# A change to a kernel

A Trainium2 kernel in raw Bass. Each change is traced through the code before it is run; then its result is given, and at the end why.

## The inputs

From the reference program:

~~~python
D_MODEL = 1024
BATCH = 1
SEQ = 512
DEPTH = 1
D_MIX = D_MODEL
D_A = D_MIX // 2
D_B = D_MIX - D_A
CHUNK = 128
H_A = 4
HD_A = D_A // H_A
H_B = 4
HD_B = D_B // H_B
CONV_W = 31
D_FF = 4 * D_MODEL
IN_COLS = 2 * D_A + 2 * D_B
EPS = 1e-6
HEAD_DIM = 64
DSA_HEADS = 8
DIFF_HEADS = 4
DIFF_DIM = 64
IDX_HEADS = 8
IDX_DIM = 64
TOPK_MAX = 256
D_FF_2 = 4 * D_MODEL
ROPE_THETA = 10000.0
Q_BLOCK = 128
NEG = -1e30
DSA_W = DSA_HEADS * HEAD_DIM
DIFF_W = DIFF_HEADS * 2 * DIFF_DIM
MIX_W = DSA_W + DIFF_W
IN_SIZES = (DSA_W, DSA_W, DSA_W,
            IDX_HEADS * IDX_DIM, IDX_DIM, IDX_HEADS,
            DIFF_W, DIFF_W, DIFF_W)
IN_COLS_2 = int(sum(IN_SIZES))
SPLIT_POINTS = tuple(int(v) for v in np.cumsum(IN_SIZES)[:-1])
f32 = jnp.float32
_drawn_inputs = setup_inputs
def setup_inputs(seed=0):
    out = dict(first_inputs(seed))
    for name, value in second_inputs(seed + 1).items():
        if name != "x":
            out[name + "_2"] = value
    return out
def setup_inputs(seed=0):
    import zlib
    import numpy as np
    out = dict(_drawn_inputs(seed))
    spreads = {}
    factors = {'sgu_ln_g': 9.54,
     'sgu_ln_b': 23.607,
     'conv_ln_b': 3.391,
     'g_post_mix_2': 3.989,
     'g_pre_mlp_2': 12.617,
     'g_post_mlp_2': 45.136,
     'g_diff_sub_2': 12.129,
     'lambda_q1_2': 43.528,
     'lambda_k1_2': 200.0,
     'lambda_q2_2': 2.781,
     'sgu_b': 3.059}
    for name, (base, spread) in spreads.items():
        noise = np.random.default_rng([zlib.crc32(name.encode()), seed]).standard_normal(out[name].shape)
        drawn = base * np.exp(spread * noise) if base else spread * noise
        out[name] = __import__('jax').numpy.asarray(drawn.astype(out[name].dtype))
    for name, factor in factors.items():
        out[name] = (out[name] * factor).astype(out[name].dtype)
    return out
~~~

## The kernel

This version passes the check below. Parts that the changes do not touch are left out, as marked.

~~~python
from contextlib import ExitStack
import math
import numpy as np
import concourse.bass as bass
from concourse import mybir
F32 = mybir.dt.float32
F32R = mybir.dt.float32r
ALU = mybir.AluOpType
ACT = mybir.ActivationFunctionType
P = 128
D = 1024
S = 512
KT = D // P
TB = S // P
FF = 4 * D
FT = FF // P
FH = FT // 2
# ... lines 18 to 23 stand in the diff
DIFF_HEADS = 4
EPS = 1e-6
NEG = -1e30
# ... lines 27 to 29 left out
ATT_SCALE = 64 ** -0.5
SLOTS = 4
WARM_MIDDLE = 3
POOL_TILES = 2
C_GLU = 0
C_V = C_GLU + 8
C_U = C_V + 4
C_OUT1 = C_U + 4
# ... lines 38 to 48 left out
E_V, E_U, E_OUT1 = 8, 12, 16
# ... lines 50 to 63 left out
PIECES = {20: 2, 21: 2, 24: 2, 27: 2, 30: 2, 31: 2, 32: 2}
# ... lines 65 to 75 left out
def pieces_at(n):
    if n < min(PIECES):
        return range(0)
    first = sum(PIECES.get(m, 3) for m in range(min(PIECES), n))
# ... lines 80 to 98 left out
def build(nc, a):
    ctx = ExitStack()
    with ctx:
# ... lines 102 to 104 left out
        def at(name, shape, dt, offset):
            return nc.alloc_sbuf_tensor_at(name, shape, dt, offset=offset)
        def sb(name, shape, dt=F32):
            offset = place[0]
            place[0] += size(shape) + (-size(shape)) % 32
            return at(name, shape, dt, offset)
        def sem(name):
            return ctx.enter_context(nc.semaphore(name))
        x = sb("x", [P, KT, S])
        xh = sb("xh", [P, KT, S], F32R)
        xl = sb("xl", [P, KT, S], F32R)
        raw = [sb(f"raw{i}", [P, 1024]) for i in range(SLOTS)]
        wh = [sb(f"wh{i}", [P, 1024], F32R) for i in range(SLOTS)]
        wl = [sb(f"wl{i}", [P, 1024], F32R) for i in range(SLOTS)]
        uh_at = place[0]
        uh = sb("uh", [P, FH, S], F32R)
        ul_at = place[0]
# ... lines 122 to 128 stand in the diff
        cols = sb("cols", [P, NCOLS])
        rb = sb("rb", [P, S])
        ss = sb("ss", [P, S])
        sq = [sb(f"sq{i}", [P, S]) for i in range(2)]
        sd = sb("sd", [P, 8])
        rn = sb("rn", [P, 8])
        rn1 = sb("rn1", [P, TB])
        fgp = sb("fgp", [P, KT])
        tmp = [sb(f"tmp{i}", [P, S]) for i in range(4)]
        tmb = [sb(f"tmb{i}", [P, S]) for i in range(4)]
        ss2 = tmp[2]
# ... lines 140 to 145 stand in the diff
        sums0 = sb("sums0", [P, DIFF_TILES])
        scaled_eps = sb("scaled_eps", [P, DIFF_TILES])
        diff_gain = sb("diff_gain", [P, 1])
        nlam = sb("nlam", [P, 8])
        behind = place[0]
# ... lines 151 to 158 stand in the diff
        rows = at("rows", [P, NROWS], F32, behind)
        mix_shift = at("mix_shift", [P, 4, P], F32, behind + 4 * NROWS)
        gpad = at("gpad", [P, 4, PAD + S], F32, behind + 7296)
        qi = at("qi", [P, 4, S], F32, uh_at)
        ka = at("ka", [P, 4, S], F32, uh_at)
        qd = at("qd", [P, 4, S], F32, uh_at + 8192)
        kd = at("kd", [P, 4, S], F32, uh_at + 16384)
        qa = at("qa", [P, 4, S], F32, uh_at + 24576)
        va = at("va", [P, TB, 512], F32, ul_at)
# ... lines 168 to 186 left out
        bank = [ctx.enter_context(nc.psum_tensor(f"bank{i}", [P, S], F32)) for i in range(8)]
        NB = bank[7]
        xg_bank = [bank[4], bank[5]]
        sq_bank = [bank[6], bank[3]]
        conv_acc = [bank[5], bank[6]]
# ... lines 192 to 196 left out
        x_loaded = [sem(f"x_loaded{k}") for k in range(KT)]
        half_loaded, gain1_loaded = sem("half_loaded"), sem("gain1_loaded")
        cols_loaded, rows_loaded, sguw_loaded, tables_loaded = (
            sem("cols_loaded"), sem("rows_loaded"), sem("sguw_loaded"), sem("tables_loaded"))
        raw_loaded = [sem(f"raw_loaded{i}") for i in range(SLOTS)]
        high_ready, split_ready, chunk_done = sem("high_ready"), sem("split_ready"), sem("chunk_done")
        slot_open = sem("slot_open")
        half_high, half_split = sem("half_high"), sem("half_split")
        consts_ready, table_loaded, sguw_masked = sem("consts_ready"), sem("table_loaded"), sem("sguw_masked")
        sums_done, sd_ready, rn_ready, bc_done, bc_used = (
            sem("sums_done"), sem("sd_ready"), sem("rn_ready"), sem("bc_done"), sem("bc_used"))
        xh_ready, xl_ready, sq_ready, sq_added = sem("xh_ready"), sem("xl_ready"), sem("sq_ready"), sem("sq_added")
        xg_ready, x1_ready, part_done, conv_pool = sem("xg_ready"), sem("x1_ready"), sem("part_done"), sem("conv_pool")
        x1_kept, tap_ready, first_even_done = sem("x1_kept"), sem("tap_ready"), sem("first_even_done")
# ... lines 211 to 218 stand in the diff
            sem("mix_sums"), sem("mix_shifts"), sem("mixed"), sem("mix_shifted"), sem("mix_used"))
        mixa_high, mixa_low, mixb_high, mixb_low = (
            sem("mixa_high"), sem("mixa_low"), sem("mixb_high"), sem("mixb_low"))
        square_ready, uh_ready, ul_ready = sem("square_ready"), sem("uh_ready"), sem("ul_ready")
        natural_done, even_out_done = sem("natural_done"), sem("even_out_done")
        gain_ready, second_mean, lam_dots, x3_ready = (
            sem("gain_ready"), sem("second_mean"), sem("lam_dots"), sem("x3_ready"))
        tables_scaled, rope_step, rope_ready = sem("tables_scaled"), sem("rope_step"), sem("rope_ready")
        rope_moved = [sem("rope_moved_even"), sem("rope_moved_odd")]
        ki_ready, ki_moved, wi_transposed, wnat_ready = (
            sem("ki_ready"), sem("ki_moved"), sem("wi_transposed"), sem("wnat_ready"))
        logit_done, relu_out, score_step, top_step = (
            sem("logit_done"), sem("relu_out"), sem("score_step"), sem("top_step"))
        scores_done, shifted, exp_done, probs_ready, turned, pT_ready, pv_done, o_kept = (
            sem("scores_done"), sem("shifted"), sem("exp_done"), sem("probs_ready"), sem("turned"),
            sem("pT_ready"), sem("pv_done"), sem("o_kept"))
        lam_exp, eps_scaled = sem("lam_exp"), sem("eps_scaled")
        ym_gained, y_scaled, y_gained, x4_ready, x4_kept = (
            sem("ym_gained"), sem("y_scaled"), sem("y_gained"), sem("x4_ready"), sem("x4_kept"))
# ... lines 238 to 240 left out
        def col(name, k, n=1):
            return cols[:, COLS[name] + k:COLS[name] + k + n]
        block = ctx.enter_context(nc.Block())
        @block.sync
        def _(sp):
# ... lines 246 to 297 left out
                    store(vector_tiles + j, 1)
            sp.wait_ge(stored, 16 * 2 * KT)
        @block.gpsimd
# ... lines 301 to 312 stand in the diff
            nc.gpsimd.memset(inv[:, 0:1], 1.0 / D).then_inc(consts_ready, 1)
            nc.gpsimd.memset(inv[:, 1:2], 1.0 / P).then_inc(consts_ready, 1)
            nc.gpsimd.memset(eps[:], EPS).then_inc(consts_ready, 1)
            nc.gpsimd.memset(gpad[:, :, 0:PAD], 0.0).then_inc(consts_ready, 1)
            def high(c):
                nc.gpsimd.tensor_scalar(wh[c][:], raw[c][:], 1.0, 1.0, ALU.mult, ALU.mult).then_inc(high_ready, 1)
# ... lines 319 to 330 left out
            nc.gpsimd.tensor_scalar(wh[0][:, 512:], raw[0][:, 512:], 1.0, 1.0, ALU.mult, ALU.mult).then_inc(high_ready, 1)
# ... lines 332 to 341 left out
            nc.gpsimd.affine_select(out=sguw[:], in_=sguw[:], compare_op=ALU.is_ge, fill=0.0, base=0,
                                    pattern=[[0, 4], [1, P]], channel_multiplier=-1).then_inc(sguw_masked, 1)
# ... lines 344 to 428 left out
        def _(pe):
            mm = nc.tensor.matmul
# ... lines 431 to 434 left out
            def chunk_transposed(s, out, mh, ml, operand=None, tiles0=0, start=True, stop=True, hooks={}):
                for k in range(8):
                    if operand is not None:
                        pe.wait_ge(operand[0], operand[1] + k + 1)
                    ks = slice(k * P, k * P + P)
                    last = three(out, wh[s][:, ks], wl[s][:, ks], mh[:, tiles0 + k], ml[:, tiles0 + k],
                                 start and k == 0, stop and k == 7)
                    if k in hooks:
                        hooks[k]()
                last.then_inc(chunk_done, 1)
            def group_natural(n0, b0, before, between=()):
                for j in range(4):
                    s = (n0 + j) % SLOTS
                    pe.wait_ge(split_ready, n0 + j + 1)
                    for t in range(TB):
                        out = bank[(b0 + t) % 4][:]
                        ts = slice(t * P, t * P + P)
                        if j == 0:
                            pe.wait_ge(evacuated, before + t + 1)
                        for kk in range(2):
                            k = 2 * j + kk
                            ws = slice(kk * 512, kk * 512 + 512)
                            mm(out, xh[:, k, ts], wh[s][:, ws], start=k == 0, stop=False)
                            mm(out, xh[:, k, ts], wl[s][:, ws], start=False, stop=False)
                            last = mm(out, xl[:, k, ts], wh[s][:, ws], start=False, stop=k == 7)
                        if j == 3 and t < 3:
                            last.then_inc(natural_done, 1)
                    last.then_inc(chunk_done, 1)
                    for stage in between[j:j + 1]:
                        stage()
            def several(n0, banks, tiles0, between=None, evacuated_before=None, lag=0):
                for turn in range(8 + lag * (len(banks) - 1)):
# ... lines 467 to 481 left out
                    for c, b in enumerate(banks):
# ... lines 483 to 488 left out
                        if k == 7:
                            last.then_inc(chunk_done, 1)
                    if between is not None:
                        between(turn)
            def norm_sums(i, src, which, ready, count, src2=None):
                if i >= 1:
                    pe.wait_ge(bc_used, i)
                pe.wait_ge(ready, count)
                for t in range(TB):
                    last = mm(NB[:, t:t + 1], src[:, t * P:t * P + P], inv[:, which:which + 1],
                              start=True, stop=True)
                if src2 is not None:
# ... lines 501 to 514 stand in the diff
                    last = mm(NB[:, at + t:at + t + 1], sq[h % 2][:, t * P:t * P + P], inv[:, 1:2],
                              start=False, stop=t == TB - 1)
                last.then_inc(sums_done, 1)
            def norm_sums_last(i, count):
                pe.wait_ge(bc_used, i)
                mm(NB[:], ident[:], eps[:, 0:1].to_broadcast([P, S]), start=True, stop=False)
                mean = inv[:, 0:1].to_broadcast([P, P])
                pe.wait_ge(sq_added, count - 1)
                for t in range(TB):
                    mm(NB[:, t * P:t * P + P], ss[:, t * P:t * P + P], mean, start=False, stop=False)
                pe.wait_ge(sq_ready, count)
                for t in range(TB):
                    last = mm(NB[:, t * P:t * P + P], sq[1][:, t * P:t * P + P], mean, start=False, stop=t == TB - 1)
                last.then_inc(sums_done, 1)
            def spread(out, r):
                for t in range(TB):
                    last = nc.tensor.transpose(out[:, t * P:t * P + P], r[:, t:t + 1].to_broadcast([P, P]), ident[:])
                return last
# ... lines 533 to 548 stand in the diff
                pe.wait_ge(evacuated, E_U + h + 1)
                for c in range(TB):
                    last = mm(bank[h][:, c * P:c * P + P], vg[:, c, h * P:h * P + P], sguw[:, h],
                              start=True, stop=True)
                last.then_inc(mixed, 1)
            def mix_weight_sums():
# ... lines 555 to 567 stand in the diff
            pe.wait_ge(split_ready, 4)
            chunk_transposed(3, bank[3][:], xh, xl, hooks={1: lambda: norm_spread(0)})
            for n in range(C_GLU + 4, C_V):
                pe.wait_ge(split_ready, n + 1)
                pe.wait_ge(evacuated, n - 3)
# ... lines 573 to 588 stand in the diff
                    pe.wait_ge(split_ready, n + 1)
                if o < 4:
                    pe.wait_ge(mixa_low, o + 1)
                else:
                    pe.wait_ge(evacuated, E_OUT1 + o - 3)
                for k in range(4):
                    pe.wait_ge(mixa_high, k + 1)
                    ws = slice(k * 256 + o % 2 * P, k * 256 + o % 2 * P + P)
                    mm(bank[o % 4][:], wh[n % SLOTS][:, ws], uh[:, k], start=k == 0, stop=False)
                    mm(bank[o % 4][:], wl[n % SLOTS][:, ws], uh[:, k], start=False, stop=False)
                for k in range(4):
                    pe.wait_ge(mixa_low, k + 1)
                    ws = slice(k * 256 + o % 2 * P, k * 256 + o % 2 * P + P)
                    last = mm(bank[o % 4][:], wh[n % SLOTS][:, ws], ul[:, k], start=False, stop=k == 3)
                last.then_inc(chunk_done if o % 2 else first_even_done, 1)
            def out1_heads(o, ks):
                for k in ks:
                    c, i = divmod(3 * o + k, 8)
                    n = C_OUT1 + 4 + c
                    pe.wait_ge(split_ready, n + 1)
                    if k == 0:
                        pe.wait_ge(evacuated, E_OUT1 + o + 5)
                    pe.wait_ge(mixb_low, k + 1)
                    ws = slice(i * P, i * P + P)
                    last = three(bank[o % 4][:], wh[n % SLOTS][:, ws], wl[n % SLOTS][:, ws],
                                 uh[:, 4 + k], ul[:, 4 + k], k == 0, k == 2)
                    if 3 * o + k in (5, 15, 23):
                        last.then_inc(chunk_done, 1)
                    elif k == 2:
                        last.then_inc(part_done, 1)
            def out1_last(o):
                n = C_OUT1 + 7
# ... lines 621 to 627 left out
                ws = slice(o * P, o * P + P)
                last = three(bank[X1_BANKS[o % 4]][:], wh[n % SLOTS][:, ws], wl[n % SLOTS][:, ws], uh[:, 7], ul[:, 7],
                             True, True)
# ... lines 631 to 654 stand in the diff
            def feed_forward(c0, e0, down0, xl0, ul0, i, squares, together, between=None):
                for h in range(2):
                    up0 = c0 + 2 * FH * h
                    first = 0
                    if h == 0:
                        first = 1
                        several(up0, range(together), xl0, between, evacuated_before=e0 - 4)
# ... lines 662 to 664 left out
                        for c in range(together, 4):
# ... lines 666 to 669 left out
                            chunk_transposed((up0 + c) % SLOTS, bank[c][:], xh, xl,
                                             hooks=norms if c == together else {})
# ... lines 672 to 895 left out
            for i in range(2):
                cs = token_half[i]
                for c in range(2):
# ... lines 899 to 903 left out
                    for k in range(8):
# ... lines 905 to 907 left out
                        if k == 7 and i == 1:
                            last.then_inc(chunk_done, 1)
# ... lines 910 to 915 left out
                        if i == 1 and c == 0 and k == 6:
                            pe.wait_ge(rn_ready, 15)
                            half_spread(half_bank[0], 0).then_inc(bc_done, 1)
            half_sums_first(1)
            half_sums_last(1)
            pe.wait_ge(rn_ready, 16)
            half_spread(half_bank[1], 1).then_inc(bc_done, 1)
            half_spread(bank[2], 1).then_inc(last_spread, 1)
        @block.scalar
        def _(act):
# ... lines 926 to 942 stand in the diff
                if i >= 2:
                    act.wait_ge(sq_added, i - 1)
# ... lines 945 to 951 stand in the diff
                if k >= 2:
                    act.wait_ge(xl_ready, k - 1)
                A(xg_bank[k % 2][:], x[:, k], ACT.Copy, scale=col("norm1", k)).then_inc(xg_ready, 1)
            for k in range(KT):
                if k >= 2:
                    act.wait_ge(sq_added, k - 1)
                A(sq_bank[k % 2][:], x[:, k], ACT.Square).then_inc(sq_ready, 1)
# ... lines 959 to 962 left out
            norm_sd(0)
            norm_rb(0, rb)
# ... lines 965 to 985 stand in the diff
            def u_gelu(j):
                act.wait_ge(evacuated, E_U + j + 1)
                A(ug[:, j], tmp[j % 2][:], ACT.Gelu).then_inc(u_ready, 1)
            def v_gelu(t):
                if t < 3:
                    act.wait_ge(natural_done, t + 1)
                else:
                    act.wait_ge(chunk_done, C_V + 4)
                A(vg[:, t], bank[t][:], ACT.Gelu, scale=rn1[:, t:t + 1]).then_inc(evacuated, 1)
            def a_high(h):
                act.wait_ge(mix_used, h + 1)
# ... lines 997 to 1027 stand in the diff
                act.wait_ge(x1_ready, k + 1)
                A(xh[:, k], x1_bank[k % 4][:], ACT.Copy, scale=col("norm2", k)).then_inc(xh_ready, 1)
                A(x[:, k], x1_bank[k % 4][:], ACT.Copy).then_inc(x1_kept, 1)
                act.wait_ge(x1_kept, k + 1)
                square(x[:, k])
            norm_sd(5)
# ... lines 1034 to 1036 left out
            def hidden(e0, u0):
                for h in range(2):
                    with act.Fori(0, FH // 4) as r:
                        for c in range(4):
# ... lines 1041 to 1043 left out
                            A(tmb[c][:], tmp[c][:], ACT.Square).then_inc(square_ready, 1)
# ... lines 1045 to 1103 left out
            def exp(n):
                diff, h, tb = tile_of(n)
                N = (tb + 1) * P
                for e in range(2):
                    slot = 2 * (n % 3) + e
                    act.wait_ge(shifted, 2 * n + e + 1)
                    total = sums0[:, n:n + 1] if diff and e == 0 else soft[:, 8 + slot:9 + slot]
# ... lines 1111 to 1220 left out
        def _(dve):
            V = nc.vector
            chain = [0]
            def link(ins):
                chain[0] += 1
                ins.then_inc(dve_chain, 1)
                dve.wait_ge(dve_chain, chain[0])
            def mul(out, p, q):
                return V.tensor_tensor(out, p, q, ALU.mult)
            squares = [0]
            lows = [0]
            def add_square(acc, first, out=None):
                i = squares[0]
                dve.wait_ge(sq_ready, i + 1)
                if first:
                    V.tensor_copy(acc[:], sq[i % 2][:]).then_inc(sq_added, 1)
                else:
                    dve.wait_ge(sq_added, i)
                    V.tensor_tensor((acc if out is None else out)[:], acc[:], sq[i % 2][:], ALU.add).then_inc(sq_added, 1)
                squares[0] += 1
            def low_part(k, src, gain):
                dve.wait_ge(xh_ready, lows[0] + 1)
                V.scalar_tensor_tensor(out=xl[:, k], in0=src, scalar=gain, in1=xh[:, k].bitcast(F32),
                                       op0=ALU.mult, op1=ALU.subtract).then_inc(xl_ready, 1)
                lows[0] += 1
            def low_of(k, src):
                dve.wait_ge(xh_ready, lows[0] + 1)
                V.tensor_tensor(xl[:, k], src, xh[:, k].bitcast(F32), ALU.subtract).then_inc(xl_ready, 1)
                lows[0] += 1
            def norm_factor(i, keep=None):
# ... lines 1251 to 1261 stand in the diff
                V.tensor_tensor(xl[:, k], xg_bank[k % 2][:], xh[:, k].bitcast(F32), ALU.subtract).then_inc(xl_ready, 1)
            lows[0] += KT
            for k in range(KT):
# ... lines 1265 to 1267 left out
                else:
                    dve.wait_ge(sq_added, k)
                    V.tensor_tensor(ss[:], sq_bank[k % 2][:], ss[:], ALU.add).then_inc(sq_added, 1)
# ... lines 1271 to 1273 left out
            dve.wait_ge(bc_used, 1)
            def value(j):
                dve.wait_ge(chunk_done, C_GLU + 2 * j + 1)
                mul(gpad[:, j, PAD:], bank[(2 * j) % 4][:], rb[:]).then_inc(evacuated, 1)
            def gate(j):
                dve.wait_ge(chunk_done, C_GLU + 2 * j + 2)
                mul(tmp[j][:], bank[(2 * j + 1) % 4][:], rb[:]).then_inc(evacuated, 1)
            def glu(j):
# ... lines 1282 to 1310 stand in the diff
                if j >= 2:
                    dve.wait_ge(u_ready, j - 1)
# ... lines 1313 to 1323 stand in the diff
                V.tensor_tensor(ul[:, 4 + h], bank[4][:], uh[:, 4 + h].bitcast(F32), ALU.subtract
                                ).then_inc(mixb_low, 1)
            def v_moments(t):
                dve.wait_ge(evacuated, E_V + t + 1)
                link(V.bn_stats(stats[:, t, 0:6], vg[:, t]))
                V.bn_aggr(mvs[:, t, 0:2], stats[:, t, 0:6]).then_inc(v_stats, 1)
            def v_factors():
# ... lines 1331 to 1333 left out
                V.tensor_scalar(mvs[:, :, 4:5], mvs[:, :, 5:6], -1.0, None, ALU.mult).then_inc(v_factor, 1)
# ... lines 1335 to 1342 left out
            def shifted_mix(h):
                dve.wait_ge(mixed, h + 1)
                dve.wait_ge(mix_shifts, 4)
                out = bank[h][:].rearrange("p (a b) -> p a b", a=TB)
                V.scalar_tensor_tensor(out=out, in0=out, scalar=col("sgu_g", h),
                                       in1=mix_shift[:, h].unsqueeze(1).to_broadcast([P, TB, P]),
                                       op0=ALU.mult, op1=ALU.add).then_inc(mix_shifted, 1)
            def gated(h):
                dve.wait_ge(mix_shifted, h + 1)
                dve.wait_ge(u_ready, h + 1)
                mul(bank[h][:], bank[h][:], ug[:, h]).then_inc(mix_used, 1)
# ... lines 1354 to 1356 left out
            def out1_first(k):
                if k % 2:
                    dve.wait_ge(chunk_done, C_OUT1 + k // 2 + 1)
                else:
                    dve.wait_ge(first_even_done, k // 2 + 1)
                V.tensor_tensor(x[:, k], bank[k % 4][:], x[:, k], ALU.add).then_inc(evacuated, 1)
            def out1_heads(k):
                if k == 1:
                    dve.wait_ge(chunk_done, C_OUT1 + 5)
                elif k == 7:
                    dve.wait_ge(chunk_done, C_OUT1 + 7)
                else:
                    dve.wait_ge(part_done, k + 1 - (k > 1))
                dve.wait_ge(evacuated, E_OUT1 + KT)
                V.tensor_tensor(x[:, k], bank[k % 4][:], x[:, k], ALU.add).then_inc(evacuated, 1)
            def out1_last(k):
                if k == 7:
                    dve.wait_ge(chunk_done, C_OUT1 + 8)
                else:
                    dve.wait_ge(part_done, 6 + k + 1)
                if k == 0:
                    dve.wait_ge(evacuated, E_OUT1 + 2 * KT)
                out = x1_bank[k % 4][:]
                V.tensor_tensor(out, out, x[:, k], ALU.add).then_inc(x1_ready, 1)
            value(0)
            gate(0)
            value(1)
            glu(0)
            conv(3)
            gate(1)
            conv(6)
            value(2)
            conv(7)
            gate(2)
            conv(7)
            value(3)
# ... lines 1393 to 1410 stand in the diff
            gated(0)
            conv(1)
# ... lines 1413 to 1424 stand in the diff
            shifted_mix(3)
            gated_low(2)
# ... lines 1427 to 1459 stand in the diff
            out1_heads(7)
            def x1_low(k):
                dve.wait_ge(x1_kept, k + 1)
                low_part(k, x1_bank[k % 4][:], col("norm2", k))
            def x1_square(k):
                i = squares[0]
                dve.wait_ge(sq_ready, i + 1)
                if k == 0:
                    V.tensor_copy(NB[:], sq[i % 2][:]).then_inc(sq_added, 1)
                else:
                    dve.wait_ge(sq_added, i)
                    V.tensor_tensor(NB[:] if k < KT - 1 else ss[:], sq[i % 2][:], NB[:], ALU.add).then_inc(sq_added, 1)
# ... lines 1472 to 1574 left out
            def index_scores(i0):
                for i in range(i0, i0 + 4):
# ... lines 1577 to 1583 left out
                    else:
                        dve.wait_ge(score_step, i)
                        ins = V.scalar_tensor_tensor(out=work[:, tb, 0:N], in0=relus[i % 4][:, 0:N], scalar=w,
# ... lines 1587 to 1635 left out
            def shift(n):
# ... lines 1637 to 1641 left out
                for e in range(2):
                    slot = 2 * (n % 3) + e
                    dve.wait_ge(scores_done, 2 * n + e + 1)
                    V.tensor_tensor_reduce(out=probs[slot][:, 0:N], in0=bank[4 + e][:, 0:N], in1=m,
                                           scale=-ATT_SCALE, scalar=3e38, op0=ALU.add, op1=ALU.min,
                                           accum_out=soft[:, slot:slot + 1]).then_inc(shifted, 1)
            def normalise(n):
# ... lines 1649 to 1655 left out
                if diff:
                    dve.wait_ge(exp_done, 2 * n + 2)
                    total = sums0[:, n:n + 1]
# ... lines 1659 to 1819 left out
def kernel(**inputs):
# ... lines 1821 to 1842 left out
    at = np.cumsum([0, 512, 512, 512, 512, 64, 8, 512, 512, 512])
# ... lines 1844 to 1879 left out
~~~

## The check

Each version is built for the chip and then run in the instruction-level simulator with its race detector on. The run must end, and the outputs must be finite and agree with the reference within bounds. A version can fail by a data race, a semaphore race, a deadlock, NaN or inf, wrong values, a read of memory that it has not written, or a refusal by the build. The simulator fills memory that was never written with NaN and refuses most reads of bytes that still belong to an earlier tile.

## Change 1, to the kernel above

~~~diff
--- before.py
+++ after.py
@@ -18,6 +18,7 @@
 TAPS = 31
 PAD = TAPS - 1
 POOL_TAPS = 10
+HEAD_NORMS = 4
 HEADS = 8
 HD = 64
 TOPK = 128
@@ -122,7 +123,6 @@
         ul = sb("ul", [P, FH, S], F32R)
         ident = sb("ident", [P, P])
         ones = sb("ones", [P, P])
-        center = sb("center", [P, P])
         mask = sb("mask", [P, S])
         inv = sb("inv", [P, 2])
         eps = sb("eps", [P, TB])
@@ -140,6 +140,8 @@
         rb2 = ss
         mvs = sb("mvs", [P, TB, 8])
         stats = sb("stats", [P, TB, 8])
+        head_mv = sb("head_mv", [P, TB, 8])
+        head_stats = sb("head_stats", [P, TB, 8])
         max8 = sb("max8", [P, 3, 8])
         wnat = sb("wnat", [P, TB, 32])
         soft = sb("soft", [P, 32])
@@ -151,8 +153,7 @@
         half = FH // 2 * S * 4
         ug = at("ug", [P, 4, S], F32, uh_at + half)
         vg = at("vg", [P, TB, 512], F32, uh_at + half + 8192)
-        conv_a = at("conv_a", [P, 2, S], F32, ul_at + half)
-        conv_o = at("conv_o", [P, 2, S], F32, ul_at + half + 4096)
+        conv_s = at("conv_s", [P, 2, S], F32, ul_at + half)
         cm = at("cm", [P, 2, S], F32, ul_at + half + 8192)
         sguw = at("sguw", [P, 4, P], F32, ul_at + half + 12288)
         conv_p = at("conv_p", [P, S], F32, ul_at + half + 14336)
@@ -211,8 +212,11 @@
         evacuated, down_out = sem("evacuated"), sem("down_out")
         dve_chain = sem("dve_chain")
         sig_ready, glu_ready, conv_step = sem("sig_ready"), sem("glu_ready"), sem("conv_step")
-        centered, cm_ready, head_sq, silu_ready = (
-            sem("centered"), sem("cm_ready"), sem("head_sq"), sem("silu_ready"))
+        first_taps, conv_summed, head_turned, head_counted, head_moments, head_std, head_factor = (
+            sem("first_taps"), sem("conv_summed"), sem("head_turned"), sem("head_counted"), sem("head_moments"),
+            sem("head_std"), sem("head_factor"))
+        head_normed, head_returned, head_sq, silu_ready = (
+            sem("head_normed"), sem("head_returned"), sem("head_sq"), sem("silu_ready"))
         u_ready, v_stats, v_std, v_factor, v_normed = (
             sem("u_ready"), sem("v_stats"), sem("v_std"), sem("v_factor"), sem("v_normed"))
         mix_sums, mix_shifts, mixed, mix_shifted, mix_used = (
@@ -301,12 +305,9 @@
         def _(pool):
             nc.gpsimd.memset(ident[:], 0.0).then_inc(consts_ready, 1)
             nc.gpsimd.memset(mask[:], 0.0).then_inc(consts_ready, 1)
-            nc.gpsimd.memset(center[:], -1.0 / P).then_inc(consts_ready, 1)
-            pool.wait_ge(consts_ready, 3)
+            pool.wait_ge(consts_ready, 2)
             nc.gpsimd.affine_select(out=ident[:], in_=ident[:], compare_op=ALU.not_equal, fill=1.0, base=0,
                                     pattern=[[-1, P]], channel_multiplier=1).then_inc(consts_ready, 1)
-            nc.gpsimd.affine_select(out=center[:], in_=center[:], compare_op=ALU.not_equal, fill=1.0 - 1.0 / P,
-                                    base=0, pattern=[[-1, P]], channel_multiplier=1).then_inc(consts_ready, 1)
             nc.gpsimd.affine_select(out=mask[:, S - P:], in_=mask[:, S - P:], compare_op=ALU.is_ge, fill=NEG,
                                     base=0, pattern=[[-1, P]], channel_multiplier=1).then_inc(consts_ready, 1)
             nc.gpsimd.memset(ones[:], 1.0).then_inc(consts_ready, 1)
@@ -501,14 +502,14 @@
                     for t in range(TB):
                         last = mm(NB[:, 4 + t:5 + t], src2[:, t * P:t * P + P], inv[:, which:which + 1],
                                   start=True, stop=True)
-                last.then_inc(sums_done, 1)
+                last.then_inc(sums_done, 1 + HEAD_NORMS if i == 0 else 1)
             def head_sums(h):
                 at = 4 * (h % 2)
                 if h == 0:
                     pe.wait_ge(bc_used, 8)
                 elif h == 2:
                     pe.wait_ge(bc_used, 10)
-                pe.wait_ge(head_sq, 5 + h)
+                pe.wait_ge(head_sq, 1 + h)
                 pe.wait_ge(eps_scaled, h + 1)
                 mm(NB[:, at:at + TB], ident[:], scaled_eps[:, TB * h:TB * h + TB], start=True, stop=False)
                 for t in range(TB):
@@ -533,16 +534,25 @@
             def norm_spread(i):
                 pe.wait_ge(rn_ready, i + 1)
                 r = rn1[:] if i == 6 else rn[:, 4:8] if i in (9, 11) else rn[:, 0:4]
-                spread(NB, r).then_inc(bc_done, 1)
-            def conv_center(h):
+                spread(NB, r).then_inc(bc_done, 1 + HEAD_NORMS if i == 0 else 1)
+            def head_turn(h):
+                pe.wait_ge(conv_summed, h + 1)
                 if h:
-                    pe.wait_ge(cm_ready, h)
-                pe.wait_ge(conv_step, (h + 1) * TAPS - (POOL_TAPS if h == 3 else 0))
-                mm(bank[4][:], center[:], conv_a[:, h % 2], start=True, stop=False)
-                if h == 3:
-                    pe.wait_ge(conv_pool, POOL_TAPS)
-                    mm(bank[4][:], center[:], conv_p[:], start=False, stop=False)
-                mm(bank[4][:], center[:], conv_o[:, h % 2], start=False, stop=True).then_inc(centered, 1)
+                    pe.wait_ge(head_normed, TB * h)
+                for t in range(TB):
+                    ts = slice(t * P, t * P + P)
+                    last = nc.tensor.transpose(bank[4][:, ts], conv_s[:, h % 2, ts], ident[:])
+                last.then_inc(head_turned, 1)
+            def head_return(h):
+                pe.wait_ge(head_normed, TB * (h + 1))
+                if h == 0:
+                    pe.wait_ge(mix_shifts, 4)
+                else:
+                    pe.wait_ge(silu_ready, h)
+                for t in range(TB):
+                    ts = slice(t * P, t * P + P)
+                    last = nc.tensor.transpose(NB[:, ts], cm[:, h % 2, ts], ident[:])
+                last.then_inc(head_returned, 1)
             def mix_tokens(h):
                 if h == 0:
                     pe.wait_ge(v_normed, TB)
@@ -555,13 +565,10 @@
                 pe.wait_ge(sguw_masked, 1)
                 pe.wait_ge(bc_used, 1)
                 mm(NB[:], ones[:], sguw[:].rearrange("p a b -> p (a b)"), start=True, stop=True).then_inc(mix_sums, 1)
-            def first_head_sums():
-                pe.wait_ge(mix_shifts, 4)
-                norm_sums(1, sq[0], 1, head_sq, 1)
             def keep_warm(turns):
                 for _ in range(turns):
                     mm(bank[0][:], ones[:], mask[:], start=True, stop=True)
-            pe.wait_ge(consts_ready, 11)
+            pe.wait_ge(consts_ready, 9)
             several(C_GLU, (0, 1), 0, lag=6)
             pe.wait_ge(split_ready, 3)
             chunk_transposed(2, bank[2][:], xh, xl, hooks={4: lambda: norm_sums(0, ss, 0, sq_added, KT)})
@@ -573,16 +580,16 @@
                 chunk_transposed(n % SLOTS, bank[n % 4][:], xh, xl)
                 if n == C_GLU + 5:
                     mix_weight_sums()
-            group_natural(C_V, 0, E_V - 4, between=(lambda: conv_center(0), first_head_sums, lambda: norm_spread(1)))
+            group_natural(C_V, 0, E_V - 4, between=(lambda: head_turn(0), lambda: None, lambda: head_return(0)))
             for m in range(4):
                 n = C_U + m
                 pe.wait_ge(split_ready, n + 1)
                 pe.wait_ge(evacuated, n - 3)
-                chunk_transposed(n % SLOTS, bank[m][:], xh, xl)
+                chunk_transposed(n % SLOTS, bank[m][:], xh, xl, hooks={4: lambda: head_turn(1)} if m == 0 else {})
                 if m:
                     mix_tokens(m - 1)
             mix_tokens(3)
-            conv_center(1)
+            head_return(1)
             def out1_first(o):
                 n = C_OUT1 + o // 2
                 if o % 2 == 0:
@@ -631,24 +638,17 @@
                 last.then_inc(chunk_done if o == 7 else part_done, 1)
             for o in range(8):
                 out1_first(o)
-                if o == 0:
-                    norm_sums(2, sq[1], 1, head_sq, 2)
-                if o == 1:
-                    norm_spread(2)
-                if o == 3:
-                    conv_center(2)
                 if o == 4:
-                    norm_sums(3, sq[0], 1, head_sq, 3)
-                if o == 5:
-                    norm_spread(3)
-            conv_center(3)
+                    head_turn(2)
+                if o == 6:
+                    head_return(2)
             for o in range(4):
-                out1_heads(o, range(2))
-            norm_sums(4, sq[1], 1, head_sq, 4)
-            for o in range(4):
-                out1_heads(o, range(2, 3))
-            norm_spread(4)
-            for o in range(4, 8):
+                out1_heads(o, range(3))
+            head_turn(3)
+            for o in range(4, 6):
+                out1_heads(o, range(3))
+            head_return(3)
+            for o in range(6, 8):
                 out1_heads(o, range(3))
             for o in range(4):
                 out1_last(o)
@@ -926,17 +926,17 @@
             A = nc.scalar.activation
             act.dma_start(cols[:, 0:8], a["cols"][:, 0:8]).then_inc(gain1_loaded, 16)
             act.dma_start(cols[:, 8:], a["cols"][:, 8:]).then_inc(cols_loaded, 16)
-            act.wait_ge(consts_ready, 11)
+            act.wait_ge(consts_ready, 9)
             A(soft[:, 0:1], eps[:, 0:1], ACT.Sqrt).then_inc(table_loaded, 1)
             def norm_sd(i):
                 act.wait_ge(sums_done, i + 1 if i < 7 else i)
-                A(sd[:, 0:TB], NB[:, 0:TB], ACT.Sqrt, bias=eps[:, 0:1]).then_inc(sd_ready, 1)
+                A(sd[:, 0:TB], NB[:, 0:TB], ACT.Sqrt, bias=eps[:, 0:1]).then_inc(sd_ready, 1 + HEAD_NORMS if i == 0 else 1)
             def norm_sd_last(i):
                 act.wait_ge(sums_done, i)
                 A(sd[:, 0:TB], NB[:].rearrange("p (a b) -> p a b", a=TB)[:, :, 0], ACT.Sqrt).then_inc(sd_ready, 1)
             def norm_rb(i, out):
                 act.wait_ge(bc_done, i + 1)
-                A(out[:], NB[:], ACT.Copy).then_inc(bc_used, 1)
+                A(out[:], NB[:], ACT.Copy).then_inc(bc_used, 1 + HEAD_NORMS if i == 0 else 1)
             squares = [0]
             def square(src, scale=1.0):
                 i = squares[0]
@@ -945,7 +945,7 @@
                 A(sq[i % 2][:], src, ACT.Square, scale=scale).then_inc(sq_ready, 1)
                 squares[0] += 1
             act.wait_ge(gain1_loaded, 16)
-            act.wait_ge(consts_ready, 11)
+            act.wait_ge(consts_ready, 9)
             for k in range(KT):
                 act.wait_ge(x_loaded[k], 16)
                 A(xh[:, k], x[:, k], ACT.Copy, scale=col("norm1", k)).then_inc(xh_ready, 1)
@@ -965,21 +965,34 @@
             def sigmoid(j):
                 act.wait_ge(evacuated, 2 * j + 2)
                 A(tmb[j][:], tmp[j][:], ACT.Sigmoid).then_inc(sig_ready, 1)
-            def head_in(h):
-                act.wait_ge(centered, h + 1)
+            def head_first_taps(j):
+                act.wait_ge(conv_summed, j)
+                act.wait_ge(glu_ready, j + 1)
+                t = POOL_TAPS if j == 3 else 0
+                A(conv_acc[0][:], gpad[:, j, t:t + S], ACT.Identity, scale=col("conv_w", j * TAPS + t),
+                  bias=col("conv_b", j)).then_inc(first_taps, 1)
+                t += 1
+                A(conv_acc[1][:], gpad[:, j, t:t + S], ACT.Copy, scale=col("conv_w", j * TAPS + t)
+                  ).then_inc(first_taps, 1)
+            def head_root(h):
+                act.wait_ge(head_moments, TB * (h + 1))
+                A(head_mv[:, :, 2:3], head_mv[:, :, 1:2], ACT.Sqrt, bias=eps[:, 0:1]).then_inc(head_std, 1)
+            def head_norm(h):
+                act.wait_ge(head_factor, h + 1)
                 if h >= 2:
-                    act.wait_ge(bc_used, h)
-                    act.wait_ge(sums_done, h)
-                A(sq[h % 2][:], bank[4][:], ACT.Square).then_inc(head_sq, 1)
-                A(cm[:, h % 2], bank[4][:], ACT.Copy).then_inc(cm_ready, 1)
+                    act.wait_ge(head_returned, h - 1)
+                for t in range(TB):
+                    ts = slice(t * P, t * P + P)
+                    A(cm[:, h % 2, ts], bank[4][:, ts], ACT.Identity, scale=head_mv[:, t, 3:4],
+                      bias=head_mv[:, t, 4:5]).then_inc(head_normed, 1)
             def head_out(h):
-                act.wait_ge(bc_used, h + 2)
+                act.wait_ge(head_returned, h + 1)
                 if h >= 2:
                     act.wait_ge(mixb_low, h - 1)
                 else:
                     act.wait_ge(glu_ready, h + 3)
                 out = bank[4] if h == 3 else tmb[2 + h % 2]
-                A(out[:], tmp[2 + h % 2][:], ACT.Silu, scale=col("conv_g", h), bias=col("conv_lb", h)
+                A(out[:], NB[:], ACT.Silu, scale=col("conv_g", h), bias=col("conv_lb", h)
                   ).then_inc(silu_ready, 1)
                 act.wait_ge(silu_ready, h + 1)
                 A(uh[:, 4 + h], out[:], ACT.Copy).then_inc(mixb_high, 1)
@@ -997,31 +1010,34 @@
                 A(uh[:, h], bank[h][:], ACT.Copy).then_inc(mixa_high, 1)
             for j in range(4):
                 sigmoid(j)
-            head_in(0)
-            norm_sd(1)
+            head_first_taps(1)
+            head_root(0)
+            head_norm(0)
             head_out(0)
             for t in range(TB):
                 v_gelu(t)
+            head_first_taps(2)
             act.wait_ge(v_stats, TB)
             A(mvs[:, :, 2:3], mvs[:, :, 1:2], ACT.Sqrt, bias=eps[:, 0:1]).then_inc(v_std, 1)
+            head_root(1)
             act.wait_ge(v_factor, 1)
             for t in range(TB):
                 A(vg[:, t], vg[:, t], ACT.Identity, scale=mvs[:, t, 3:4], bias=mvs[:, t, 4:5]).then_inc(v_normed, 1)
+            head_norm(1)
             for h in range(4):
                 u_gelu(h)
                 if h:
                     a_high(h - 1)
             a_high(3)
-            head_in(1)
-            norm_sd(2)
             head_out(1)
             A(soft[:, 0:1], eps[:, 0:1], ACT.Sqrt).then_inc(table_loaded, 1)
-            head_in(2)
-            norm_sd(3)
+            head_first_taps(3)
+            head_root(2)
+            head_norm(2)
             head_out(2)
             A(soft[:, 0:1], eps[:, 0:1], ACT.Sqrt).then_inc(table_loaded, 1)
-            head_in(3)
-            norm_sd(4)
+            head_root(3)
+            head_norm(3)
             head_out(3)
             A(soft[:, 0:1], eps[:, 0:1], ACT.Sqrt).then_inc(table_loaded, 1)
             for k in range(KT):
@@ -1251,11 +1267,11 @@
                 dve.wait_ge(sd_ready, i + 1 if i < 8 else i - 1)
                 if i:
                     dve.wait_ge(bc_done, i)
-                V.reciprocal(rn[:, 0:TB], sd[:, 0:TB]).then_inc(rn_ready, 1)
+                V.reciprocal(rn[:, 0:TB], sd[:, 0:TB]).then_inc(rn_ready, 1 + HEAD_NORMS if i == 0 else 1)
                 if keep is not None:
                     dve.wait_ge(rn_ready, i + 1)
                     link(V.tensor_copy(keep[:], rn[:, 0:TB]))
-            dve.wait_ge(consts_ready, 11)
+            dve.wait_ge(consts_ready, 9)
             for k in range(KT):
                 dve.wait_ge(xh_ready, k + 1)
                 dve.wait_ge(xg_ready, k + 1)
@@ -1282,29 +1298,54 @@
                 dve.wait_ge(sig_ready, j + 1)
                 mul(gpad[:, j, PAD:], gpad[:, j, PAD:], tmb[j][:]).then_inc(glu_ready, 1)
             steps = [0]
-            DVE_TAPS = [(j, t) for j in range(4) for t in range(POOL_TAPS if j == 3 else 0, TAPS)]
+            DVE_TAPS = [(j, t) for j in range(4) for t in range((POOL_TAPS if j == 3 else 0) + (2 if j else 0), TAPS)]
             def conv(taps):
                 for i in range(steps[0], steps[0] + taps):
                     j, t = DVE_TAPS[i]
                     first = t - (POOL_TAPS if j == 3 else 0)
                     if first == 0:
                         dve.wait_ge(glu_ready, j + 1)
-                    if t == TAPS - 2 and j >= 2:
-                        dve.wait_ge(centered, j - 1)
-                    acc = conv_acc[i % 2][:]
+                    acc = conv_acc[first % 2][:]
                     src = gpad[:, j, t:t + S]
                     w = col("conv_w", j * TAPS + t)
-                    if i >= 2:
+                    if j and first < 4:
+                        dve.wait_ge(first_taps, 2 * (j - 1) + first - 1)
+                    elif i >= 2:
                         dve.wait_ge(conv_step, i - 1)
                     if first == 0:
                         ins = V.tensor_scalar(acc, src, w, col("conv_b", j), ALU.mult, ALU.add)
                     elif first == 1:
                         ins = V.tensor_scalar(acc, src, w, None, ALU.mult)
                     else:
-                        out = (conv_o if t % 2 else conv_a)[:, j % 2] if t >= TAPS - 2 else acc
+                        if t == TAPS - 2 and j >= 2:
+                            dve.wait_ge(head_turned, j - 1)
+                        out = conv_s[:, j % 2] if t == TAPS - 2 else acc
                         ins = V.scalar_tensor_tensor(out=out, in0=src, scalar=w, in1=acc, op0=ALU.mult, op1=ALU.add)
                     ins.then_inc(conv_step, 1)
                 steps[0] += taps
+            def conv_sum(j):
+                assert steps[0] == len([1 for jj, _ in DVE_TAPS if jj <= j])
+                dve.wait_ge(conv_step, steps[0])
+                total = conv_s[:, j % 2]
+                if j < 3:
+                    V.tensor_tensor(total, conv_acc[0][:], total, ALU.add).then_inc(conv_summed, 1)
+                else:
+                    link(V.tensor_tensor(conv_acc[0][:], conv_acc[0][:], total, ALU.add))
+                    dve.wait_ge(conv_pool, POOL_TAPS)
+                    V.tensor_tensor(total, conv_acc[0][:], conv_p[:], ALU.add).then_inc(conv_summed, 1)
+            def head_moment(h):
+                dve.wait_ge(head_turned, h + 1)
+                for t in range(TB):
+                    V.bn_stats(head_stats[:, t, 0:6], bank[4][:, t * P:t * P + P]).then_inc(head_counted, 1)
+                for t in range(TB):
+                    dve.wait_ge(head_counted, TB * h + t + 1)
+                    V.bn_aggr(head_mv[:, t, 0:2], head_stats[:, t, 0:6]).then_inc(head_moments, 1)
+            def head_factors(h):
+                dve.wait_ge(head_std, h + 1)
+                dve.wait_ge(head_moments, TB * (h + 1))
+                link(V.reciprocal(head_mv[:, :, 3:4], head_mv[:, :, 2:3]))
+                V.scalar_tensor_tensor(out=head_mv[:, :, 4:5], in0=head_mv[:, :, 0:1], scalar=-1.0,
+                                       in1=head_mv[:, :, 3:4], op0=ALU.mult, op1=ALU.mult).then_inc(head_factor, 1)
             def u_scale(j):
                 dve.wait_ge(chunk_done, C_U + j + 1)
                 dve.wait_ge(evacuated, E_U)
@@ -1313,11 +1354,6 @@
                 else:
                     dve.wait_ge(sig_ready, 4)
                 mul(tmp[j % 2][:], bank[j % 4][:], rb[:]).then_inc(evacuated, 1)
-            def head_scale(h):
-                dve.wait_ge(bc_done, h + 2)
-                if h >= 2:
-                    dve.wait_ge(silu_ready, h - 1)
-                mul(tmp[2 + h % 2][:], cm[:, h % 2], NB[:]).then_inc(bc_used, 1)
             def head_low(h):
                 dve.wait_ge(mixb_high, h + 1)
                 dve.wait_ge(mixb_low, h)
@@ -1393,18 +1429,22 @@
             conv(7)
             gate(3)
             conv(1)
+            conv_sum(0)
             shift_of_mix()
-            conv(18)
-            norm_factor(1)
-            conv(8)
-            head_scale(0)
-            conv(8)
+            conv(10)
+            head_moment(0)
+            conv(4)
+            head_factors(0)
+            conv(15)
+            conv_sum(1)
             for t in range(TB):
                 v_moments(t)
-            conv(3)
+            head_moment(1)
+            u_scale(0)
+            conv(2)
             v_factors()
-            u_scale(0)
-            conv(7)
+            head_factors(1)
+            conv(4)
             u_scale(1)
             conv(1)
             shifted_mix(0)
@@ -1413,12 +1453,11 @@
             gated_low(0)
             conv(4)
             u_scale(2)
-            conv(1)
             shifted_mix(1)
             gated(1)
             conv(1)
             gated_low(1)
-            conv(3)
+            conv(4)
             u_scale(3)
             shifted_mix(2)
             gated(2)
@@ -1427,33 +1466,35 @@
             gated(3)
             conv(1)
             gated_low(3)
-            conv(4)
+            conv(2)
             out1_first(0)
-            conv(2)
-            norm_factor(2)
-            conv(2)
+            conv(3)
             out1_first(1)
-            head_scale(1)
             conv(3)
             out1_first(2)
             conv(3)
+            conv_sum(2)
             out1_first(3)
-            conv(6)
+            conv(3)
             out1_first(4)
+            conv(3)
+            head_moment(2)
+            out1_first(5)
             conv(2)
-            norm_factor(3)
+            head_factors(2)
             conv(2)
-            out1_first(5)
-            head_scale(2)
+            out1_first(6)
             conv(3)
-            out1_first(6)
             out1_first(7)
-            assert steps[0] == 4 * TAPS - POOL_TAPS
-            norm_factor(4)
-            for k in range(4):
+            conv(3)
+            out1_heads(0)
+            conv(3)
+            conv_sum(3)
+            for k in range(1, 4):
                 out1_heads(k)
-            head_scale(3)
+            head_moment(3)
             out1_heads(4)
+            head_factors(3)
             out1_heads(5)
             head_low(3)
             out1_heads(6)
~~~

### Trace

1. Hunks in order.
- `HEAD_NORMS = 4` is added and `center` dropped. `head_mv` and `head_stats` are added. `conv_a` and `conv_o` give way to `conv_s` at `ul_at + half`.
- New semaphores: `first_taps`, `conv_summed`, `head_turned`, `head_counted`, `head_moments`, `head_std`, `head_factor`, `head_normed`, `head_returned`.
- Pool constants: two `center` instructions go, and waits on `consts_ready` change from 11 to 9.
- PE: norm 0 increments by 5, `head_sums` waits for `1 + h`, and `head_turn` (bank 4) and `head_return` (NB) replace `conv_center` and norms 1 to 4.
- PE output 1: the calls of `out1_heads` are reordered to `range(3)` for every `o`.
- ACT: `head_first_taps` (banks 5, 6), `head_root`, `head_norm` and `head_out` reading NB.
- DVE: new `DVE_TAPS`, `conv_sum`, `head_moment`, `head_factors` and a new interleaving.

2. Space and constants. `center` frees 512 bytes and the two new tiles take 256. With half = 16384, `conv_s` covers 16384..20480 of `ul`. `ul[:, 4 + h]` ends at 16384, and `cm` starts at 24576. The Pool increments are ident, mask, two selects, ones, two inv, eps and gpad, which is 9. The printed waits agree.

3. Renumbered counters. After norm 0, `sums_done`, `sd_ready`, `rn_ready`, `bc_done` and `bc_used` each stand at 5, where norms 0 to 4 formerly left them. Norm 5 waits for 6 through `i + 1`. `head_sq` loses four increments, and `head_sums` waits for `1 + h` in place of `5 + h`. These agree.

4. Tap counts. Head 0 has 31 taps, heads 1 and 2 have 29, and head 3 has 31 - 10 - 2 = 19, so the total is 108.
- Head 0: 3+6+7+7+7+1 = 31.
- Head 1: 10+4+15 = 29.
- Head 2: 2+4+1+1+4+1+4+1+2+3+3+3 = 29.
- Head 3: 3+3+2+2+3+3+3 = 19.
Each `conv_sum` assertion holds (31, 60, 89, 108).

5. Are the accumulators ordered across ACT and DVE? For j = 1, `first` = 2 waits for `first_taps` 1 and `first` = 3 waits for 2. For j = 3 the waits are 5 and 6. ACT waits `conv_summed, j` before it writes banks 5 and 6, and `conv_sum` waits for all `conv_step`. At `first` = 4 the wait `i - 1` covers tap i-2. The tap t = 29 reads `conv_acc[1]` and writes `conv_s`, and t = 30 stays in `conv_acc[0]`, which `conv_sum` adds. `gpad` is reached after ACT's `glu_ready, j + 1`, so DVE inherits that order. Each DVE instruction here has at most one PSUM tensor input.

6. Are bank 4 and the moment tiles reused safely? `head_turn(1)` waits `head_normed, 4`, so ACT has read bank 4, and DVE's statistics preceded it through `head_moments`, `head_std` and `head_factor`. `bn_aggr` waits `head_counted` per tile. The columns of `head_mv` for the next head are written only after `head_turned`, which stands behind `head_normed`. `cm` slot reuse waits `head_returned, h - 1`, and `conv_s` reuse at j = 2 waits `head_turned, 1`. NB is rewritten only after `silu_ready, h`, and for h = 0 after `mix_shifts, 4`.

7. Does anything wait in a circle? `head_first_taps(2)` is issued on ACT before `v_stats`, and DVE's `conv(2)` needs only that. `head_moment(1)` needs `head_turn(1)` in chunk C_U, which needs `conv_summed` 2, already issued on DVE. `head_first_taps(3)` follows `head_out(1)`, which needs `head_return(1)` after `mix_tokens(3)`. `head_moment(2)` needs the turn after `out1_first(4)` on PE, whose `evacuated` 17 is DVE's `out1_first(0)`. `head_return(2)` needs `head_factors(2)`, which stands before DVE's `out1_first(6)`. DVE's `out1_heads(0)` needs `mixb_low` 3, not head 3. No circle shows in the printed lines.

8. The reordered `out1_heads`. Weight tile 3o+k lies in chunk `C_OUT1 + 4 + c`, with `c, i = divmod(3 * o + k, 8)`. Chunk c = 0 (number 20, slot 0) holds tiles 0..7. Release is `if 3 * o + k in (5, 15, 23): last.then_inc(chunk_done, 1)`, and no hunk touches that line.
Formerly k = 0, 1 ran for o = 0..3 (tiles 0,1,3,4,6,7,9,10), then k = 2 (tiles 2,5,8,11). The last tile of chunk 20 issued was indeed 5.
The new loop `out1_heads(o, range(3))` runs 0,1,2,3,4,5,6,7,8. Tile 5 now comes before tiles 6 and 7.

9. Is the early release harmless? `chunk_done` stands at 20 after `out1_first`, and tile 5 makes it 21, the number that declares chunk 20 finished. Tile 6 (o = 2, k = 0) then still reads `wh[0]` and `wl[0]` columns 768..895, and tile 7 reads 896..1023. Tile 6 also stands behind `pe.wait_ge(evacuated, E_OUT1 + o + 5)` = 23.
Chunk 24 is the next in slot 0 (24 % 4). The waits of its writers are among lines left out. `chunk_done` is the only increment PE gives on a finished chunk there, and `last` of tile 7 (k = 1) increments nothing at all. Its completion is visible only through later PE increments, the first being `part_done` at tile 8.

10. Does any printed line hold the refill back until tile 8? DVE's `out1_heads(1)` itself waits for `chunk_done, C_OUT1 + 5`, so 21 is used as tile 5's completion. Nothing printed ties a write of `wh[0]` or `wl[0]` to `part_done` 2. PE executing in order does not help, because the overwriting engine is another one, and the Trainium skill's overview says engines run in parallel with only semaphores between them. A refill released at 21 is unordered with the reads by tiles 6 and 7.

11. The other two releases. Tile 15 (o = 5, k = 0) is the last of chunk 21 in the new order, and tile 23 the last of chunk 22. Both stay right. `part_done` falls on o = 0,2,3,4,5,6 as DVE's count `k + 1 - (k > 1)` expects.

12. Weighing. The head norm path closes on its own semaphores. The fault is the unchanged release at tile 5 beside the changed tile order: slot 0 is handed over while tiles 6 and 7 have yet to read it. The race detector should report the refill of `wh[0]`/`wl[0]` against those PE reads, before any output is compared. The remaining doubt is the refill's unseen wait.

Verdict before the run: it fails with a data race (chance of passing: 14 in 100).

### Result

The version failed with a data race.

~~~text
RaceCondition: Single-core race (core 0)
WRITE(wh0_56) without proper synchronization with prior op READ(wh0_56) which is PE instruction #549, but this WRITE is only synchronized with PE instructions through #547.
Prior Instruction I-1465 :  PE Matmult out=[dt.float32@bank2_set:[[512, 128], [1, 512]]] in=[dt.float32r@ul_65_set+2048:[[8192, 128], [1, 512]], dt.float32r@wh0_56_set+768:[[1024, 128], [1, 128]]] start_tensor_calc=False stop_tensor_calc=False tile_size=(128, 128) tile_position=(0, 0) 
Current Instruction I-546 :  PL TensorScalarPtr out=[dt.float32r@wh0_56_set:[[1024, 128], [1, 1024]]] in=[dt.float32@raw0_52_set:[[1024, 128], [1, 1024]], 1, 1] op0=AluOpType.mult reverse0=False op1=AluOpType.mult reverse1=False apply_transpose=False is_tensor_scalar_addr=False is_scalar_tensor_tensor=False is_tensor_tensor_scan=False negate_second_output=False  update:S[high_ready]++1
~~~

## Trying a fix

Steps 8 to 10 found it. The prior read, `wh0` at +768 into `bank2`, is tile 6 (PE #549). Pool's rewrite of `wh0` is covered only through #547. Releasing chunk 20 at tile 7 also covers tile 5 for DVE's wait, so `part_done` can keep its counts.

~~~diff
--- before.py
+++ after.py
@@ -620,7 +620,7 @@
                     last = three(bank[o % 4][:], wh[n % SLOTS][:, ws], wl[n % SLOTS][:, ws],
                                  uh[:, 4 + k], ul[:, 4 + k], k == 0, k == 2)
-                    if 3 * o + k in (5, 15, 23):
+                    if 3 * o + k in (7, 15, 23):
                         last.then_inc(chunk_done, 1)
-                    elif k == 2:
+                    elif k == 2 and o != 1:
                         last.then_inc(part_done, 1)
             def out1_last(o):
~~~

Tile 7 is the last reader of slot 0 in the new order, so the refill then follows tiles 6 and 7. Tile 5 must increment nothing, or every later `part_done` wait would pass early. DVE's `out1_heads(1)` now waits for tile 7, which needs only `evacuated` 23 and `mixb_low` 2, so no circle forms. The main risk is a later fault in the head path that this race hid. Chance of passing: 86 in 100.

The patched version passed the check.

The pass confirms the release at tile 7 and the unchanged counts; the patched version was not run on a chip. It cures the race and keeps the new tile order. It gives up an overlap: DVE's `out1_heads(1)` can no longer run beside tiles 6 and 7. The forecast's "needs only `evacuated` 23 and `mixb_low` 2" is false: tile 7 also waits for `split_ready` 21, and tiles 2 and 5 before it for `mixb_low` 3. That "the refill then follows tiles 6 and 7" rested on a wait of Pool among the lines left out; that it counts `chunk_done` is inferred from the message and borne out by the pass.

## Why change 1 failed

A release must come no earlier than the completion of the last read, in issue order, of what it hands over. Before the change tile 5 was issued after tiles 6 and 7, because k = 2 ran in a later loop; that order protected the same line.

The Trainium skill's page "Trainium Architecture — The Big Picture" gives the ground: engines run in parallel and synchronize only through semaphores. On a chip the refill could land first and PE multiply the wrong weights (not run); the race is not the checker's alone.

The trace in hindsight. The trace's verdict was right. Step 8 decided it, by writing out the old and new tile orders against the release at tile 5; step 9 named tile 6 with columns 768..895. Steps 9 and 10 rested on the refill's unseen wait, and step 12 kept it as the remaining doubt; the result settles it for `wh0` against tile 6. The message says nothing on tile 7 or `wl[0]`. Step 7 also rested on left-out lines, since the increments of `mixb_low` for heads 0 to 2 are not printed. Step 11's releases at tiles 15 and 23, and its `part_done` count, stand in the patched version, which also ran to its end without a circle of waits.

To carry over. When a change reorders the reads of a reused buffer, such as a weight slot, list the new issue order and check that each hard-coded release still sits on the last reader of what it hands over, or on a later compute instruction of that engine. If the release moves, recount every wait on the semaphores it shared.
